# A change to a kernel

A Trainium2 kernel in raw Bass. Each change is traced through the code before it is run; then its result is given, and at the end why.

## The inputs

From the reference program:

~~~python
D_MODEL = 1024
BATCH = 1
SEQ = 256
DEPTH = 2
N_MIXERS = 2
CONV_WIDTH = 31
SSM_GROUP = 16
SSM_GROUPS = D_MODEL // SSM_GROUP
SSM_STATE = 64
DT_MIN = 1e-3
DT_MAX = 1e-1
D_FF_DENSE = 2816
N_EXPERTS = 8
TOP_K = 2
D_FF_EXPERT = 3584
NORM_EPS = 1e-6
N_CONV_LAYERS = (DEPTH + 1) // 2
N_SSM_LAYERS = DEPTH // 2
kernel_name = "hybrid_conformer_s5_moe_adaln"
F32 = jnp.float32
~~~

The reference program's inputs, by name, type and shape:

~~~text
x: float32 [1, 256, 1024]
c: float32 [1, 1024]
mod_w: float32 [2, 1024, 6144]
mod_b: float32 [2, 6144]
norm1_g: float32 [2, 1024]
norm2_g: float32 [2, 1024]
conv_w_pw1: float32 [1, 1024, 2048]
conv_b_pw1: float32 [1, 2048]
conv_w_dw: float32 [1, 31, 1024]
conv_b_dw: float32 [1, 1024]
conv_ln_g: float32 [1, 1024]
conv_ln_b: float32 [1, 1024]
conv_w_pw2: float32 [1, 1024, 1024]
conv_b_pw2: float32 [1, 1024]
ssm_a_re: float32 [1, 64, 64]
ssm_a_im: float32 [1, 64, 64]
ssm_log_dt: float32 [1, 64]
ssm_b_re: float32 [1, 64, 64, 16]
ssm_b_im: float32 [1, 64, 64, 16]
ssm_c_re: float32 [1, 64, 16, 64]
ssm_c_im: float32 [1, 64, 16, 64]
ssm_d: float32 [1, 1024]
ssm_w_glu: float32 [1, 1024, 2048]
ssm_b_glu: float32 [1, 2048]
ffn_w_gate: float32 [1, 1024, 2816]
ffn_w_up: float32 [1, 1024, 2816]
ffn_w_down: float32 [1, 2816, 1024]
moe_w_router: float32 [1, 1024, 8]
moe_b_router: float32 [1, 8]
moe_w_gate: float32 [1, 8, 1024, 3584]
moe_w_up: float32 [1, 8, 1024, 3584]
moe_w_down: float32 [1, 8, 3584, 1024]
final_norm_g: float32 [1024]
~~~

## The kernel

This version passes the check below. Parts that the changes do not touch are left out, as marked.

~~~python
from contextlib import ExitStack
import numpy as np
import concourse.bass as bass
from concourse import mybir
F32 = mybir.dt.float32
F32R = mybir.dt.float32r
I32 = mybir.dt.int32
ACT = mybir.ActivationFunctionType
ALU = mybir.AluOpType
AX = mybir.AxisListType
P = 128
D, T, DEPTH = 1024, 256, 2
KC = D // P
TB = T // P
TAPS = 31
GROUPS, GC, NS = 64, 16, 64
TILES = GROUPS * NS // P
FD, FE, NE = 2816, 3584, 8
# ... lines 19 to 57 stand in the diff
def expert_halves():
    out = []
# ... lines 60 to 64 left out
HALVES = expert_halves()
# ... lines 66 to 70 left out
HW = 2048
# ... lines 72 to 77 left out
MAX_ITEMS = NE + 3
# ... lines 79 to 83 left out
ROWS = {}
# ... lines 85 to 93 left out
        ROWS[_n] = (_tile, _r, _k)
        _r += _k
ROW_TILES = [96, 128, TAPS * KC - 128, 112, 96]
def trunk(nc, x, c, mod_w, mod_b, norm1_g, norm2_g, w_pw1, b_pw1, w_dw, b_dw, ln_g, ln_b, w_pw2,
# ... lines 98 to 100 left out
    with ctx:
        BASE = 16512
        def at(name, shape, offset, dtype=F32):
            return nc.alloc_sbuf_tensor_at(name, shape, dtype, offset=BASE + offset)
        def sem(name):
            return ctx.enter_context(nc.semaphore(name))
        KB = 1024
        ring = at("ring", [P, RAW_SLOTS * HW], 0)
        LOW = 80 * KB
        bbT = [at(f"bbT_{n}", [P, KC, P], LOW + 4 * KB * n) for n, _ in enumerate("ri")]
        cT = [at(f"cT_{n}", [P, KC, P], LOW + 8 * KB + 4 * KB * n) for n, _ in enumerate("ri")]
        modacc = at("modacc", [P, 2, 512], LOW + 16 * KB)
# ... lines 113 to 116 left out
        B = 112 * KB
        x_tok = at("x_tok", [P, TB, D], B)
        PAD = T + TAPS - 1
        upad = at("upad", [P, KC, PAD], B + 8 * KB)
        conv = at("conv", [P, KC, T], B + 17 * KB + 512)
        rows = at("rows", [P, len(ROW_TILES), P], B + 26 * KB)
# ... lines 123 to 138 left out
        hT = at("hT", [P, KC, T], 176 * KB)
        yT = at("yT", [P, KC, T], 184 * KB)
        xe_hi = at("xe_hi", [P, KC, P], 176 * KB, F32R)
        xe_lo = at("xe_lo", [P, KC, P], 180 * KB, F32R)
        hh = at("hh", [P, 2, 4, P], 184 * KB, F32R)
        hl = at("hl", [P, 2, 4, P], 188 * KB, F32R)
        M = 192 * KB
        ident = at("ident", [P, P], M)
        ones = at("ones", [P, P], M + 512)
# ... lines 148 to 159 stand in the diff
        tmp = at("tmp", [P, 2, 512], M + 11072)
        silu_g = at("silu_g", [P, 512], M + 11072)
        hid_e = at("hid_e", [P, 512], M + 13120)
        rt = at("rt", [P, 12, TB, NE], M + 4256)
        tri = at("tri", [P, P], M + 6976)
        iota_s = at("iota_s", [P, P], M + 6976 + 512)
        wr = at("wr", [P, KC, NE], B)
        R = M + 15168
        logit = at("logit", [P, TB, NE], R)
        items = at("items", [P, MAX_ITEMS + 1, 4], R + 64)
# ... lines 170 to 174 left out
        ldt_rows = at("ldt_rows", [P, 4], R + 416)
        psum = [ctx.enter_context(nc.psum_tensor(f"bank{n}", [P, 512], F32)) for n in range(8)]
        def col(name, i=0):
            tile, r, _ = ROWS[name]
            return cols[:, tile, r + i:r + i + 1]
        def colv(name, i, n):
            tile, r, _ = ROWS[name]
            return cols[:, tile, r + i:r + i + n]
        def dw(tap, kc):
            r = tap * KC + kc
            return cols[:, 1 + r // P, r % P:r % P + 1]
        def early(n, parts):
            s = slot_of(n)
            return ring[:, s * 4096:(s + 1) * 4096].rearrange("p (k n) -> p k n", k=parts)
        x_in, rows_in, s5_in, wr_in, fg_in, out_done = (
            sem(n) for n in ("x_in", "rows_in", "s5_in", "wr_in", "fg_in", "out_done"))
        arr = [sem(f"arr{n}") for n in range(EARLY_SLOTS)]
# ... lines 192 to 201 stand in the diff
        pair_done, sig_ready, pair_used = sem("pair_done"), sem("sig_ready"), sem("pair_used")
        conv_ready, mean_sum, cent_ready = sem("conv_ready"), sem("mean_sum"), sem("cent_ready")
# ... lines 204 to 210 stand in the diff
        act_own, pool_own = sem("act_own"), sem("pool_own")
        ones_pad = sem("ones_pad")
        bu_done, bu_used, scan_ready, prod_d, prod_p, prod_used, ys_pre, z_ready = (
            sem(n) for n in ("bu_done", "bu_used", "scan_ready", "prod_d", "prod_p", "prod_used",
                             "ys_pre", "z_ready"))
        log_done, rank_done, mask_ready, diag_ready, g2_done = (
            sem(n) for n in ("log_done", "rank_done", "mask_ready", "diag_ready", "g2_done"))
        tok_t, tok_c, exp2_in, exp2 = sem("tok_t"), sem("tok_c"), sem("exp2_in"), sem("exp2")
        items_ready, g2row_ready = sem("items_ready"), sem("g2row_ready")
        raw_in = [sem(f"raw_in{n}") for n in range(RAW_SLOTS)]
        hi_ready, lo_ready, hi_used, lo_used = (sem(n) for n in ("hi_ready", "lo_ready", "hi_used", "lo_used"))
        s_ready, he_ready, t_done, hh_ready, hl_ready = (
            sem(n) for n in ("s_ready", "he_ready", "t_done", "hh_ready", "hl_ready"))
        yx_ready, comb_done, comb_used = (sem(n) for n in ("yx_ready", "comb_done", "comb_used"))
        sel_ready, selg_ready, selg_t, selgT_ready = (sem(n) for n in ("sel_ready", "selg_ready", "selg_t", "selgT_ready"))
        gath_done, xh_ready, xl_ready = sem("gath_done"), sem("xh_ready"), sem("xl_ready")
        fin_var, fin_std, fin_ready = (sem(n) for n in ("fin_var", "fin_std", "fin_ready"))
        selgT_zero, now_ready, acc_half = sem("selgT_zero"), sem("now_ready"), sem("acc_half")
        block = ctx.enter_context(nc.Block())
# ... lines 230 to 254 stand in the diff
                    w = w_pw1 if kind == "pw1" else w_glu
                    for g in range(2):
                        src = w[0, :, g * D + i * 256:g * D + (i + 1) * 256]
                        sp.dma_start(early(n, KC)[:, :, g * 256:(g + 1) * 256],
                                     src.rearrange("(k p) n -> p k n", p=P)).then_inc(a, 16)
                elif kind == "gu":
# ... lines 261 to 264 left out
                elif kind == "pw2":
                    src = w_pw2[0, :, i * 512:(i + 1) * 512]
                    sp.dma_start(early(n, KC), src.rearrange("(k p) n -> p k n", p=P)).then_inc(a, 16)
                else:
                    src = w_down[0, i * 256:(i + 1) * 256, :]
                    sp.dma_start(early(n, 4)[:, 0:2, :], src.rearrange("(k p) n -> p k n", p=P)).then_inc(a, 16)
            def half(e, n):
                kind, j, h = HALVES[n]
                s = n % RAW_SLOTS
                e1 = bass.ds(e, 1)
                if kind == "D":
                    src = e_down[0, e1, j * 512 + h * 256:j * 512 + (h + 1) * 256, :]
                    src = src.rearrange("e (k p) n -> p (e k) n", p=P)
                    dst = ring[:, s * HW:(s + 1) * HW].rearrange("p (k n) -> p k n", k=2)
                else:
# ... lines 280 to 282 left out
                    dst = ring[:, s * HW:(s + 1) * HW].rearrange("p (k n) -> p k n", k=4)
# ... lines 284 to 315 left out
        def _(pool):
# ... lines 317 to 357 left out
            pool.wait_ge(pool_own, own + 1)
            pool.affine_select(out=tri[:, :], in_=tri[:, :], compare_op=ALU.is_ge, fill=0.0,
# ... lines 360 to 389 stand in the diff
                act.dma_start(craw[n][:, :, :], w[0].rearrange("g c s -> (g c) s").rearrange("(k p) s -> p k s", p=P)).then_inc(s5_in, 16)
            for n, k in enumerate(ROW_TILES):
                act.wait_ge(rows_t, 4 if n < 4 else 5)
# ... lines 393 to 402 stand in the diff
                    act.wait_ge(ready, first(kc))
                    act.activation(dst[:, kc, :], src[:, kc, :], ACT.Square).then_inc(sq_ready, 1)
            def root(k):
                act.wait_ge(var_ready, k + 1)
                act.activation(nrm[:, 1, :], nrm[:, 0, :], ACT.Sqrt).then_inc(std_ready, 1)
            def shifted(k, func, shift, src):
# ... lines 409 to 419 stand in the diff
                for n in range(KC):
                    act.wait_ge(pair_done, k0 + n + 1)
                    if k0 + n >= 2:
                        act.wait_ge(pair_used, k0 + n - 1)
                    act.activation(tmp[:, n % 2, 0:T], psum[4 + n % 2][:, T:2 * T], ACT.Sigmoid,
                                   bias=bias(n)).then_inc(sig_ready, 1)
            def s5_copies(ns):
                for n in ns:
                    act.wait_ge(blk_t, n + 1)
                    src = psum[n % 2][:, :].rearrange("p (k s) -> p k s", k=4)
                    dst = (bbT[n // 2] if n < 4 else cT[n // 2 - 2])[:, (n % 2) * 4:(n % 2) * 4 + 4, :]
# ... lines 431 to 439 stand in the diff
                if n >= 2:
                    act.wait_ge(h2_ready, n - 1)
                act.activation(tmp[:, n % 2, 0:T], psum[4 + n % 2][:, 0:T], ACT.Identity,
                               scale=mc(0, G1, n), bias=ab[:, 2, n:n + 1]).then_inc(pw2_tmp, 1)
            squares(hT, sq, h2_ready, lambda kc: kc + 1)
# ... lines 445 to 455 left out
            for b in range(FBLOCKS):
                for f in (2 * b, 2 * b + 1):
                    act.wait_ge(gu_done, f + 1)
# ... lines 459 to 473 stand in the diff
            squares(hT, sq_late, h4_ready, lambda kc: kc + 1)
            root(4)
            shifted(4, ACT.Identity, lambda kc: mc(1, SH2, kc), yT)
            act.wait_ge(exp2_in, 1)
            act.activation(rt[:, 4, :, 1], rt[:, 4, :, 0], ACT.Exp).then_inc(exp2, 1)
            for n in range(8):
                act.wait_ge(tok_t, n + 1)
                src = psum[n % 4][:, :]
                dst = (acc if n < 4 else y_tok)[:, (n // 2) % 2, (n % 2) * 512:(n % 2) * 512 + 512]
                act.activation(dst, src, ACT.Copy).then_inc(tok_c, 1)
            for n in range(2):
                act.wait_ge(g2_done, n + 1)
                act.activation(g2_row[:, n * 512:(n + 1) * 512], psum[4 + n][:, :], ACT.Copy).then_inc(g2row_ready, 1)
            for g in range(2):
                act.wait_ge(gath_done, g + 1)
                act.activation(xe_hi[:, 4 * g:4 * g + 4, :], psum[7][:, :].rearrange("p (k s) -> p k s", k=4),
                               ACT.Copy).then_inc(xh_ready, 1)
            act.wait_ge(items_ready, 1)
            total = act.value_load(count_i[0:1, 0:1], min_val=NE, max_val=MAX_ITEMS)
            with act.Fori(0, total) as i:
                for n in range(NH):
# ... lines 495 to 512 left out
                    if g is not None:
                        act.wait_ge(gath_done, i * 2 + g + 3)
                        act.activation(xe_hi[:, 4 * g:4 * g + 4, :],
                                       psum[7][:, :].rearrange("p (k s) -> p k s", k=4),
                                       ACT.Copy).then_inc(xh_ready, 1)
# ... lines 518 to 528 left out
        def _(v):
            links = [0]
            def link(ins):
                links[0] += 1
                ins.then_inc(chain, 1)
                v.wait_ge(chain, links[0])
            v.wait_ge(rows_in, 16 * len(ROWS))
            for g in range(2):
# ... lines 537 to 542 stand in the diff
                link(v.tensor_reduce(masks[:, g:g + 1], idv[:, g], axis=AX.XY, op=ALU.add))
            for g in range(2):
# ... lines 545 to 576 left out
            def variance(k, waited, sums):
                v.wait_ge(sum_ready, k + 1)
                v.tensor_scalar(nrm[:, 0, :], psum[7][:, 0:T], 1.0 / D, EPS, ALU.mult, ALU.add).then_inc(var_ready, 1)
# ... lines 580 to 584 left out
                link(v.scalar_tensor_tensor(nrm[:, 1, :], nrm[:, 1, :], 1.5, nrm[:, 2, :], ALU.add, ALU.mult))
            def scaled(dst, src, gain):
# ... lines 587 to 596 stand in the diff
                v.scalar_tensor_tensor(ab[:, o, :], mc(l, m), 1.0, colv(name, l * KC, KC),
                                       ALU.add, ALU.mult).then_inc(ab_ready, 1)
# ... lines 599 to 627 left out
            for n in range(2):
# ... lines 629 to 639 stand in the diff
                v.wait_ge(sig_ready, n + 1)
# ... lines 641 to 655 stand in the diff
            link(v.tensor_scalar(nrm[:, 2, :], psum[7][:, 0:T], 1.0 / D, None, ALU.mult))
            for kc in range(KC):
                v.tensor_tensor(conv[:, kc, :], conv[:, kc, :], nrm[:, 2, :], ALU.subtract).then_inc(cent_ready, 1)
            variance(1, None, None)
            rsqrt(1)
            scaled(conv, conv, lambda kc: col("ln_g", kc))
            for n in range(KC):
                v.wait_ge(pw2_tmp, n + 1)
                v.tensor_tensor(hT[:, n, :], hT[:, n, :], tmp[:, n % 2, 0:T], ALU.add).then_inc(h2_ready, 1)
            v.wait_ge(ab_ready, 3)
# ... lines 666 to 692 stand in the diff
                    if f >= 4:
# ... lines 694 to 704 stand in the diff
                    link(v.scalar_tensor_tensor(tabc[:, made, :], iota_t[:, :], sp5[:, 13, i:i + 1],
                                                tabs[:, made, :], ALU.mult, ALU.subtract))
                    link(v.scalar_tensor_tensor(tabc[:, made, :], iota_t[:, :], sp5[:, 14, i:i + 1],
# ... lines 708 to 723 stand in the diff
            v.wait_ge(tab_ready, TILES)
            ta, tb_ = tmp[:, 0, :], tmp[:, 1, :]
            for b in range(NB):
# ... lines 727 to 757 left out
                if b % 4 == 1 and b > 1:
                    mm = b // 4 - 1
                    v.wait_ge(prod_used, 4 * mm + 4)
                    for k in range(2):
                        kc = 2 * mm + k
                        v.scalar_tensor_tensor(yT[:, kc, :], yT[:, kc, :], col("ssm_d", kc),
                                               psum[4 + mm % 2][:, k * T:(k + 1) * T], ALU.mult, ALU.add).then_inc(ys_pre, 1)
            v.wait_ge(prod_used, NB)
            for k in range(2):
# ... lines 767 to 772 stand in the diff
                                       tmp[:, n % 2, 0:T], ALU.add, ALU.mult).then_inc(pair_used, 1)
                v.wait_ge(pair_used, KC + n + 1)
                v.scalar_tensor_tensor(hT[:, n, :], tmp[:, n % 2, T:2 * T], mc(1, G1, n), hT[:, n, :],
# ... lines 776 to 783 left out
            v.wait_ge(log_done, TB)
# ... lines 785 to 914 left out
        def _(pe):
            mm = nc.tensor.matmul
            pe.wait_ge(consts, 2)
            pe.wait_ge(rows_ready, 1)
            for n, k in enumerate(ROW_TILES):
                nc.tensor.transpose(psum[0 if n < 4 else 1][:, (n % 4) * P:(n % 4) * P + k], rows[0:k, n, :],
                                    ident[0:k, 0:k]).then_inc(rows_t, 1)
            pe.wait_ge(x_in, 32)
            for n in range(4):
                if n >= 2:
                    pe.wait_ge(h_ready, n - 1)
# ... lines 926 to 932 stand in the diff
                for kc in range(KC):
                    pe.wait_ge(ready, base + kc + 1)
                    ins = mm(psum[7][:, 0:T], ones[:, :], src[:, kc, :], start=kc == 0, stop=kc == KC - 1)
                ins.then_inc(done, 1)
            def pairs(kind, k0, ready):
                for n in range(KC):
                    t = WHERE[(kind, n // 2)]
                    if n % 2 == 0:
                        pe.wait_ge(arr[slot_of(t)], arrived_count(t))
# ... lines 942 to 944 left out
                    for kc in range(KC):
                        if n == 0:
                            pe.wait_ge(ready, kc + 1 if k0 == 0 else KC)
                        mm(psum[4 + n % 2][:, 0:T], w[:, kc, (n % 2) * P:(n % 2) * P + P], yT[:, kc, :],
                           start=kc == 0, stop=kc == KC - 1)
                    for kc in range(KC):
                        o = 256 + (n % 2) * P
# ... lines 952 to 987 stand in the diff
                    pe.wait_ge(blk_c, n - 1)
                src = bblk[n // 2] if n < 4 else cblk[n // 2 - 2]
                for k in range(4):
                    kc = (n % 2) * 4 + k
# ... lines 992 to 997 stand in the diff
            for n in range(KC):
                t = WHERE[("pw2", n // 4)]
                if n % 4 == 0:
                    pe.wait_ge(arr[slot_of(t)], arrived_count(t))
# ... lines 1002 to 1004 left out
                for kc in range(KC):
                    if n == 0:
                        pe.wait_ge(y_ready, KC + kc + 1)
# ... lines 1008 to 1011 left out
            def down(b):
                t = WHERE[("down", b)]
                pe.wait_ge(arr[slot_of(t)], arrived_count(t))
                w = early(t, 4)
# ... lines 1016 to 1022 stand in the diff
                                 hid[:, f % 4, :], start=f == 0 and n % 2 == 0, stop=f == 2 * FBLOCKS - 1,
                                 skip_group_check=True)
                    ins.then_inc(down_used, 1)
            for b in range(FBLOCKS):
                t = WHERE[("gu", b)]
                pe.wait_ge(arr[slot_of(t)], arrived_count(t))
                w = early(t, KC)
                for k in range(2):
# ... lines 1031 to 1033 left out
                    for g in range(2):
                        for kc in range(KC):
                            if f == 0 and g == 0:
                                pe.wait_ge(y_ready, 2 * KC + kc + 1)
                            o = g * 256 + k * P
# ... lines 1039 to 1050 stand in the diff
                if b >= 2:
                    pe.wait_ge(bu_used, b - 1)
                for k in range(2):
                    kc = 2 * m + k
                    pe.wait_ge(y_ready, 3 * KC + kc + 1)
# ... lines 1056 to 1060 left out
            def c_products(b):
                m, qq = b // 4, b % 4
                if qq == 0 and m >= 2:
                    pe.wait_ge(ys_pre, 2 * (m - 1))
                pe.wait_ge(prod_d, 2 * b + 2)
                pe.wait_ge(prod_p, 2 * b + 2)
                for k in range(2):
                    kc = 2 * m + k
                    for t in range(4):
                        ins = mm(psum[4 + m % 2][32 * qq:32 * qq + 32, k * T:(k + 1) * T],
                                 cT[t // 2][:, kc, 32 * qq:32 * qq + 32], prod[:, t, k, :],
                                 start=t == 0, stop=t == 3)
                ins.then_inc(prod_used, 1)
            b_products(0)
# ... lines 1075 to 1082 stand in the diff
                for kc in range(KC):
                    pe.wait_ge(y_ready, 4 * KC + kc + 1)
                    mm(psum[6][:, 64 * tb:64 * tb + NE], yT[:, kc, tb * P:(tb + 1) * P], wr[:, kc, :],
                       start=kc == 0, stop=False)
                mm(psum[6][:, 64 * tb:64 * tb + NE], ones[0:1, :], brow[0:1, :], start=False, stop=True).then_inc(log_done, 1)
# ... lines 1088 to 1101 left out
            mm(psum[6][:, 256:256 + NE], ones[:, :], rt[:, 2, 1, :], start=False, stop=True).then_inc(rank_done, 1)
# ... lines 1103 to 1128 left out
            def product(i, n):
                kind, j, h = HALVES[n]
# ... lines 1131 to 1140 left out
                else:
                    if n == 0:
                        pe.wait_ge(xl_ready, i * 2 + 2)
                    bank = psum[(0 if kind == "G" else 2) + j % 2]
# ... lines 1145 to 1199 left out
def kernel(**inputs):
# ... lines 1201 to 1206 left out
    for name in _INS:
        a = _np.ascontiguousarray(inputs[name])
        arrays[f"in_{name}_dram"] = a
        args.append(nc.dram_tensor(f"in_{name}_dram", a.shape, _mybir.dt.from_np(a.dtype),
                                   kind="ExternalInput").ap())
# ... lines 1212 to 1215 left out
~~~

## The check

Each version is built for the chip and then run in the instruction-level simulator with its race detector on. The run must end, and the outputs must be finite and agree with the reference within bounds. A version can fail by a data race, a semaphore race, a deadlock, NaN or inf, wrong values, a read of memory that it has not written, or a refusal by the build. The simulator fills memory that was never written with NaN and refuses most reads of bytes that still belong to an earlier tile.

## Change 1, to the kernel above

~~~diff
--- before.py
+++ after.py
@@ -19,39 +19,41 @@
 FBLOCKS = FD // 256
 EPS = 1e-6
 EARLY_SLOTS = 5
-MODS_AT = [0, 2, 1, 2, 1, 2, 1, 2, 1, 1, 1]
 SH1, SC1, G1, SH2, SC2, G2 = range(6)
+MOD_ORDER = [(0, SC1), (0, SH1), (0, G1), (0, SC2), (0, SH2), (0, G2),
+             (1, SC1), (1, SH1), (1, G1), (1, SC2), (1, SH2), (1, G2)]
+CONV_MODS, FFN_MODS, S5_MODS = 2, 6, 8
+FFN_MOD_BLOCKS = (2, 4, 6, 8)
 def early_stream():
-    tiles = [("mod", (0, v, h), "pe") for v in (SC1, SH1) for h in range(2)]
-    tiles += [("pw1", q, "pe") for q in range(4)]
-    tiles += [("mod", (0, v, h), "pe") for v in (G1, SC2, SH2) for h in range(2)]
-    tiles += [("pw2", q, "pe") for q in range(2)]
-    late = [("mod", (l, v, h), "dve") for l, v in
-            ((0, G2), (1, SC1), (1, SH1), (1, G1), (1, SC2), (1, SH2), (1, G2)) for h in range(2)]
+    mods = [("mod", 2 * k + h) for k in range(len(MOD_ORDER)) for h in range(2)]
+    tiles = mods[:2 * CONV_MODS]
+    tiles += [("pw1", q) for q in range(4)]
+    tiles += mods[2 * CONV_MODS:2 * FFN_MODS]
+    tiles += [("pw2", q) for q in range(2)]
+    late = mods[2 * FFN_MODS:2 * S5_MODS]
     for b in range(FBLOCKS):
-        tiles.append(("gu", b, "pe"))
+        tiles.append(("gu", b))
+        if b in FFN_MOD_BLOCKS:
+            tiles.append(late.pop(0))
         if b:
-            tiles.append(("down", b - 1, "pe"))
-        tiles += [late.pop(0) for _ in range(MODS_AT[b])]
-    tiles.append(("down", FBLOCKS - 1, "pe"))
-    tiles += [("glu", q, "pe") for q in range(4)]
+            tiles.append(("down", b - 1))
+    tiles.append(("down", FBLOCKS - 1))
+    tiles += mods[2 * S5_MODS:]
+    tiles += [("glu", q) for q in range(4)]
     assert not late
     return tiles
 STREAM = early_stream()
 SHIFT = -len(STREAM) % EARLY_SLOTS
-WHERE = {(k, i): n for n, (k, i, _) in enumerate(STREAM)}
+WHERE = {(k, i): n for n, (k, i) in enumerate(STREAM)}
 DMAS_OF = {"mod": 1, "pw1": 2, "pw2": 1, "gu": 2, "down": 1, "glu": 2}
 def slot_of(n):
     return (n + SHIFT) % EARLY_SLOTS
 def arrived_count(n):
     return 16 * sum(DMAS_OF[STREAM[m][0]] for m in range(n + 1) if slot_of(m) == slot_of(n))
-LATE_MODS = [i for k, i, who in STREAM if who == "dve"]
-EARLY_MODS = [i for k, i, who in STREAM if k == "mod" and who == "pe"]
 def consumed(n):
-    kind, i, who = STREAM[n]
-    if kind == "mod":
-        return ("modacc_ready", LATE_MODS.index(i) + 1) if who == "dve" else ("modp", EARLY_MODS.index(i) + 1)
-    return {"pw1": ("pair_done", 2 * i + 2), "glu": ("pair_done", KC + 2 * i + 2),
+    kind, i = STREAM[n]
+    return {"mod": ("mod_part", i + 1),
+            "pw1": ("pair_done", 2 * i + 2), "glu": ("pair_done", KC + 2 * i + 2),
             "pw2": ("pw2_done", 4 * i + 4), "gu": ("gu_done", 2 * i + 2),
             "down": ("down_used", 2 * i + 2)}[kind]
 FT = FE // 512
@@ -148,12 +150,16 @@
         cols = at("cols", [P, len(ROW_TILES), P], M + 1024)
         modc = at("modc", [P, DEPTH * 6, KC], M + 3584)
         ab = at("ab", [P, 8, KC], M + 3968)
-        cond = at("cond", [P, KC], M + 4224)
+        cond = at("cond", [P, KC, 32], B + 61 * KB)
+        cond_late = at("cond_late", [P, KC, 32], M + 1024 + 512)
+        sum_col = at("sum_col", [P, 1], M + 4224)
+        modraw = at("modraw", [P, DEPTH * 6, KC], M + 15616)
         sp5 = at("sp5", [P, 20, TILES], M + 4256)
         sp5i = at("sp5i", [P, TILES], M + 6816, I32)
         masks = at("masks", [P, 4], M + 6944)
         iota_t = at("iota_t", [P, T], M + 6976)
         nrm = at("nrm", [P, 3, T], M + 8000)
+        modacc_s5 = at("modacc_s5", [P, 512], M + 8000)
         sel = at("sel", [P, TB, P], M + 8000)
         selg = at("selg", [P, TB, P], M + 9024)
         selgT = at("selgT", [P, T], M + 10048)
@@ -192,10 +198,10 @@
         consts = sem("consts")
         rows_ready = sem("rows_ready")
         rows_t, cols_ready = sem("rows_t"), sem("cols_ready")
-        cond_ready = sem("cond_ready")
+        cond_ready, sum_col_ready = sem("cond_ready"), sem("sum_col_ready")
         x_t, h_ready = sem("x_t"), sem("h_ready")
-        modp, modc_ready = sem("modp"), sem("modc_ready")
-        modacc_ready = sem("modacc_ready")
+        mod_part, mod_acc, mod_sum, mod_raw, modc_ready = (
+            sem(n) for n in ("mod_part", "mod_acc", "mod_sum", "mod_raw", "modc_ready"))
         ab_ready = sem("ab_ready")
         sq_ready, sum_ready, var_ready, std_ready = (sem(n) for n in ("sq_ready", "sum_ready", "var_ready", "std_ready"))
         raw_ready, y_ready = sem("raw_ready"), sem("y_ready")
@@ -204,7 +210,7 @@
         pw2_done, pw2_tmp, h2_ready = sem("pw2_done"), sem("pw2_tmp"), sem("h2_ready")
         gu_done, gsil, hid_ready, down_used = (sem(n) for n in ("gu_done", "gsil", "hid_ready", "down_used"))
         h3_ready, h4_ready = sem("h3_ready"), sem("h4_ready")
-        chain = sem("chain")
+        chain, tap = sem("chain"), sem("tap")
         blk_ready, blk_t, blk_c = sem("blk_ready"), sem("blk_t"), sem("blk_c")
         trig_in, trig, trig_out = sem("trig_in"), sem("trig"), sem("trig_out")
         rnd_ready, frac_ready, sin_ready, tab_ready = (sem(n) for n in ("rnd_ready", "frac_ready", "sin_ready", "tab_ready"))
@@ -230,25 +236,53 @@
         S5_TABLE_ORDER = [(2 * m + k) * 4 + q for m in range(4) for q in range(4) for k in range(2)]
         TABLES_AT = [0, 4, 4] + [3] * 8
         NB = 16
-        MOD_ORDER = [(0, SC1), (0, SH1), (0, G1), (0, SC2), (0, SH2),
-                     (0, G2), (1, SC1), (1, SH1), (1, G1), (1, SC2), (1, SH2), (1, G2)]
-        PE_MODS = 5
-        MOD_BANK = [6, 3, 6, 2, 3, 7, 6, 7, 6, 7, 6, 7]
+        def mod_place(m):
+            if m < 2 * FFN_MODS:
+                return psum[3 + 3 * (m % 2)], psum[2], modacc[:, m % 2, :].rearrange("p (a n) -> p a n", a=2)
+            if m < 2 * S5_MODS:
+                return psum[6], psum[7], tmp[:, :, T:2 * T]
+            return psum[6], psum[7], modacc_s5[:, :].rearrange("p (a n) -> p a n", a=2)
         def mc(l, v, kc=None):
             a = modc[:, l * 6 + v, :]
             return a if kc is None else a[:, kc:kc + 1]
-        CONSUMED = {"modacc_ready": modacc_ready, "modp": modp, "pair_done": pair_done,
+        CONSUMED = {"mod_part": mod_part, "pair_done": pair_done,
                     "pw2_done": pw2_done, "gu_done": gu_done, "down_used": down_used}
+        dwr = w_dw[0].rearrange("t (k p) -> (t k) p", p=P)
+        row_srcs = {
+            "mod_b": mod_b.rearrange("l (k p) -> (l k) p", p=P),
+            "dw_lo": dwr[0:P, :], "dw_hi": dwr[P:TAPS * KC, :],
+            "c": c.rearrange("a (k p) -> (a k) p", p=P),
+            "norm1_g": norm1_g.rearrange("l (k p) -> (l k) p", p=P),
+            "norm2_g": norm2_g.rearrange("l (k p) -> (l k) p", p=P),
+            "b_pw1": b_pw1.rearrange("a (k p) -> (a k) p", p=P),
+            "b_dw": b_dw.rearrange("a (k p) -> (a k) p", p=P),
+            "ln_g": ln_g.rearrange("a (k p) -> (a k) p", p=P),
+            "ln_b": ln_b.rearrange("a (k p) -> (a k) p", p=P),
+            "b_pw2": b_pw2.rearrange("a (k p) -> (a k) p", p=P),
+            "ssm_d": ssm_d.rearrange("a (k p) -> (a k) p", p=P),
+            "b_glu": b_glu.rearrange("a (k p) -> (a k) p", p=P),
+            "a_re": a_re[0].rearrange("(i g) s -> i (g s)", g=2),
+            "a_im": a_im[0].rearrange("(i g) s -> i (g s)", g=2),
+            "log_dt": log_dt[0].rearrange("(i g) -> i g", g=2),
+        }
+        ROW_NAMES = sorted(ROWS, key=lambda name: name != "c")
+        def load_rows(eng, names):
+            for name in names:
+                tile, r, k = ROWS[name]
+                dst = ldt_rows[r:r + k, 0:2] if name == "log_dt" else rows[r:r + k, tile, :]
+                eng.dma_start(dst, row_srcs[name]).then_inc(rows_in, 16)
         @block.sync
         def _(sp):
-            for n, (kind, i, who) in enumerate(STREAM):
+            sp.dma_start(x_tok[:, 0, :], x[0, 0:P, :]).then_inc(x_in, 16)
+            load_rows(sp, ROW_NAMES[1::2])
+            for n, (kind, i) in enumerate(STREAM):
                 prev = n - EARLY_SLOTS
                 if prev >= 0:
                     name, count = consumed(prev)
                     sp.wait_ge(CONSUMED[name], count)
                 a = arr[slot_of(n)]
                 if kind == "mod":
-                    l, v, h = i
+                    (l, v), h = MOD_ORDER[i // 2], i % 2
                     src = mod_w[l, :, v * D + h * 512:v * D + (h + 1) * 512]
                     sp.dma_start(early(n, KC), src.rearrange("(k p) n -> p k n", p=P)).then_inc(a, 16)
                 elif kind in ("pw1", "glu"):
@@ -360,30 +394,8 @@
                                base=0, pattern=[[1, P]], channel_multiplier=-1).then_inc(consts, 1)
         @block.scalar
         def _(act):
-            for tb in range(TB):
-                act.dma_start(x_tok[:, tb, :], x[0, tb * P:(tb + 1) * P, :]).then_inc(x_in, 16)
-            dwr = w_dw[0].rearrange("t (k p) -> (t k) p", p=P)
-            srcs = {
-                "mod_b": mod_b.rearrange("l (k p) -> (l k) p", p=P),
-                "dw_lo": dwr[0:P, :], "dw_hi": dwr[P:TAPS * KC, :],
-                "c": c.rearrange("a (k p) -> (a k) p", p=P),
-                "norm1_g": norm1_g.rearrange("l (k p) -> (l k) p", p=P),
-                "norm2_g": norm2_g.rearrange("l (k p) -> (l k) p", p=P),
-                "b_pw1": b_pw1.rearrange("a (k p) -> (a k) p", p=P),
-                "b_dw": b_dw.rearrange("a (k p) -> (a k) p", p=P),
-                "ln_g": ln_g.rearrange("a (k p) -> (a k) p", p=P),
-                "ln_b": ln_b.rearrange("a (k p) -> (a k) p", p=P),
-                "b_pw2": b_pw2.rearrange("a (k p) -> (a k) p", p=P),
-                "ssm_d": ssm_d.rearrange("a (k p) -> (a k) p", p=P),
-                "b_glu": b_glu.rearrange("a (k p) -> (a k) p", p=P),
-                "a_re": a_re[0].rearrange("(i g) s -> i (g s)", g=2),
-                "a_im": a_im[0].rearrange("(i g) s -> i (g s)", g=2),
-                "log_dt": log_dt[0].rearrange("(i g) -> i g", g=2),
-            }
-            for name, (tile, r, k) in ROWS.items():
-                w = 2 if name == "log_dt" else P
-                act.dma_start(rows[r:r + k, tile, 0:w] if name != "log_dt" else ldt_rows[64:96, 0:2],
-                              srcs[name]).then_inc(rows_in, 16)
+            load_rows(act, ROW_NAMES[0::2])
+            act.dma_start(x_tok[:, 1, :], x[0, P:2 * P, :]).then_inc(x_in, 16)
             for n, w in enumerate((b_re, b_im)):
                 act.dma_start(braw[n][:, :, :], w[0].rearrange("g s c -> (g s) c").rearrange("(i p) c -> p i c", p=P)).then_inc(s5_in, 16)
             for n, w in enumerate((c_re, c_im)):
@@ -393,10 +405,11 @@
                 act.activation(cols[:, n, 0:k], psum[0 if n < 4 else 1][:, (n % 4) * P:(n % 4) * P + k],
                                ACT.Copy).then_inc(cols_ready, 1)
             act.wait_ge(cols_ready, 4)
-            act.activation(cond[:, :], colv("c", 0, KC), ACT.Silu).then_inc(cond_ready, 1)
+            act.activation(cond[:, :, :], colv("c", 0, KC).unsqueeze(2).broadcast_to([P, KC, 32]),
+                           ACT.Silu).then_inc(cond_ready, 1)
             for n in range(4):
                 act.wait_ge(x_t, n + 1)
-                act.activation(hT[:, 2 * n:2 * n + 2, :], psum[2 + n % 2][:, :].rearrange("p (k t) -> p k t", k=2),
+                act.activation(hT[:, 2 * n:2 * n + 2, :], psum[4 + n % 2][:, :].rearrange("p (k t) -> p k t", k=2),
                                ACT.Copy).then_inc(h_ready, 1)
             def squares(src, dst, ready, first):
                 for kc in range(KC):
@@ -409,11 +422,24 @@
                 for kc in range(KC):
                     act.wait_ge(raw_ready, k * KC + kc + 1)
                     act.activation(yT[:, kc, :], src[:, kc, :], func, bias=shift(kc)).then_inc(y_ready, 1)
+            def mod_copy(m):
+                act.wait_ge(mod_part, m + 1)
+                bank, _, dst = mod_place(m)
+                if m >= 2:
+                    act.wait_ge(mod_sum, m - 1)
+                act.activation(dst, bank[:, :].rearrange("p (a n) -> p a n", a=2), ACT.Copy).then_inc(mod_acc, 1)
+            def mod_vector(k):
+                act.wait_ge(mod_sum, 2 * k + 2)
+                act.activation(modraw[:, k, :], mod_place(2 * k)[1][:, 0:KC], ACT.Copy).then_inc(mod_raw, 1)
             squares(hT, sq, h_ready, lambda kc: kc // 2 + 1)
             root(0)
             act.wait_ge(trig_in, 1)
             act.activation(sp5[:, 11, :], sp5[:, 8, :], ACT.Sin).then_inc(trig, 1)
             act.activation(sp5[:, 12, :], sp5[:, 8, :], ACT.Sin, scale=0.5).then_inc(trig, 1)
+            for k in range(CONV_MODS):
+                mod_copy(2 * k)
+                mod_copy(2 * k + 1)
+                mod_vector(k)
             act.wait_ge(modc_ready, 2)
             shifted(0, ACT.Identity, lambda kc: mc(0, SH1, kc), yT)
             def sigmoids(k0, bias):
@@ -431,9 +457,14 @@
                     act.activation(dst, src, ACT.Copy).then_inc(blk_c, 1)
             sigmoids(0, lambda n: col("b_pw1", KC + n))
             s5_copies(range(8))
+            for k in range(CONV_MODS, FFN_MODS):
+                mod_copy(2 * k)
+                mod_copy(2 * k + 1)
+                mod_vector(k)
             squares(conv, sq, cent_ready, lambda kc: kc + 1)
             root(1)
             shifted(1, ACT.Silu, lambda kc: col("ln_b", kc), conv)
+            act.activation(cond_late[:, :, :], cond[:, :, :], ACT.Copy).then_inc(cond_ready, 1)
             act.wait_ge(ab_ready, 3)
             for n in range(KC):
                 act.wait_ge(pw2_done, n + 1)
@@ -459,15 +490,27 @@
                     if f >= 2:
                         act.wait_ge(hid_ready, f - 1)
                     act.activation(tmp[:, f % 2, 0:T], psum[4 + f % 2][:, 0:T], ACT.Silu).then_inc(gsil, 1)
+                if b in FFN_MOD_BLOCKS:
+                    m = 2 * FFN_MODS + FFN_MOD_BLOCKS.index(b)
+                    mod_copy(m)
                 for _ in range(TABLES_AT[b]):
                     sin_tables(made)
                     made += 1
+                if b in FFN_MOD_BLOCKS and m % 2:
+                    mod_vector(m // 2)
             squares(hT, sq, h3_ready, lambda kc: kc + 1)
             root(3)
             shifted(3, ACT.Identity, lambda kc: mc(1, SH1, kc), yT)
-            for kc in range(KC):
-                act.wait_ge(ys_pre, kc + 1)
-                act.activation(yT[:, kc, :], yT[:, kc, :], ACT.Gelu_apprx_tanh).then_inc(z_ready, 1)
+            kc = 0
+            for b in range(NB):
+                if b % 2 == 0:
+                    mod_copy(2 * S5_MODS + b // 2)
+                    if b % 4 == 2:
+                        mod_vector(S5_MODS + b // 4)
+                for _ in range(2 * (b in (5, 9, 13)) + 2 * (b == NB - 1)):
+                    act.wait_ge(ys_pre, kc + 1)
+                    act.activation(yT[:, kc, :], yT[:, kc, :], ACT.Gelu_apprx_tanh).then_inc(z_ready, 1)
+                    kc += 1
             sigmoids(KC, lambda n: col("b_glu", KC + n))
             act.dma_start(wr[:, :, :], w_router[0].rearrange("(k p) e -> p k e", p=P)).then_inc(wr_in, 16)
             act.dma_start(brow[:, :], b_router).then_inc(wr_in, 16)
@@ -537,6 +580,7 @@
                 ins = v.tensor_copy(rows[64:96, 4, g * NS:(g + 1) * NS],
                                     ldt_rows[64:96, g:g + 1].broadcast_to([32, NS]))
             ins.then_inc(rows_ready, 1)
+            v.memset(sum_col[:, :], 1.0 / 32).then_inc(sum_col_ready, 1)
             v.wait_ge(consts, 2)
             idv = ident[:, :].rearrange("p (a g c) -> p g a c", g=2, c=GC)
             for g in range(2):
@@ -587,10 +631,10 @@
                 for kc in range(KC):
                     v.scalar_tensor_tensor(dst[:, kc, :], src[:, kc, :], gain(kc), nrm[:, 1, :],
                                            ALU.mult, ALU.mult).then_inc(raw_ready, 1)
-            def mod_evac(k):
+            def mod_bias(k):
                 l, m = MOD_ORDER[k]
-                v.wait_ge(modp, 2 * k + 2)
-                v.tensor_tensor(mc(l, m), psum[MOD_BANK[k]][:, 0:KC], colv("mod_b", (l * 6 + m) * KC, KC),
+                v.wait_ge(mod_raw, k + 1)
+                v.tensor_tensor(mc(l, m), modraw[:, k, :], colv("mod_b", (l * 6 + m) * KC, KC),
                                 ALU.add).then_inc(modc_ready, 1)
                 v.wait_ge(modc_ready, k + 1)
             def gain_cols(o, l, m, name):
@@ -629,11 +673,11 @@
                 for g in range(2):
                     v.tensor_scalar(cblk[n][:, :, g * NS:(g + 1) * NS], craw[n][:, :, :],
                                     masks[:, 2 * n + g:2 * n + g + 1], None, ALU.mult).then_inc(blk_ready, 1)
-            mod_evac(0)
+            mod_bias(0)
             gain_cols(0, 0, SC1, "norm1_g")
             v.wait_ge(ab_ready, 1)
             scaled(yT, hT, lambda kc: ab[:, 0, kc:kc + 1])
-            mod_evac(1)
+            mod_bias(1)
             v.wait_ge(ones_pad, 1)
             v.wait_ge(x_t, 4)
             for n in range(KC):
@@ -641,15 +685,17 @@
                 v.scalar_tensor_tensor(upad[:, n, TAPS - 1:PAD], psum[4 + n % 2][:, 0:T], col("b_pw1", n),
                                        tmp[:, n % 2, 0:T], ALU.add, ALU.mult).then_inc(pair_used, 1)
                 v.wait_ge(pair_used, n + 1)
-                link(v.tensor_scalar(conv[:, n, :], upad[:, n, 0:T], dw(0, n), col("b_dw", n), ALU.mult, ALU.add))
-                for k in range(1, TAPS):
-                    ins = v.scalar_tensor_tensor(conv[:, n, :], upad[:, n, k:k + T], dw(k, n),
-                                                 conv[:, n, :], ALU.mult, ALU.add)
-                    if k < TAPS - 1:
-                        link(ins)
-                ins.then_inc(conv_ready, 1)
-            for k in (2, 3, 4):
-                mod_evac(k)
+                even, odd = conv[:, n, :], tmp[:, n % 2, T:2 * T]
+                v.tensor_scalar(even, upad[:, n, 0:T], dw(0, n), col("b_dw", n), ALU.mult, ALU.add).then_inc(tap, 1)
+                v.tensor_scalar(odd, upad[:, n, 1:1 + T], dw(1, n), None, ALU.mult).then_inc(tap, 1)
+                for k in range(2, TAPS):
+                    o = odd if k % 2 else even
+                    v.wait_ge(tap, n * TAPS + k - 1)
+                    v.scalar_tensor_tensor(o, upad[:, n, k:k + T], dw(k, n), o, ALU.mult, ALU.add).then_inc(tap, 1)
+                v.wait_ge(tap, (n + 1) * TAPS)
+                v.tensor_tensor(even, even, odd, ALU.add).then_inc(conv_ready, 1)
+            for k in range(CONV_MODS, FFN_MODS):
+                mod_bias(k)
             v.tensor_tensor(ab[:, 2, :], mc(0, G1), colv("b_pw2", 0, KC), ALU.mult).then_inc(ab_ready, 1)
             gain_cols(1, 0, SC2, "norm2_g")
             v.wait_ge(mean_sum, 1)
@@ -666,27 +712,7 @@
             variance(2, None, None)
             rsqrt(2)
             scaled(yT, hT, lambda kc: ab[:, 1, kc:kc + 1])
-            mods = [i for k, i, w in STREAM if w == "dve"]
-            done_mods = [0]
-            def mod_tile():
-                m = done_mods[0]
-                done_mods[0] += 1
-                n = WHERE[("mod", mods[m])]
-                w = early(n, KC)
-                v.wait_ge(arr[slot_of(n)], arrived_count(n))
-                if m >= 2:
-                    v.wait_ge(modp, 2 * PE_MODS + m - 1)
-                dst = modacc[:, m % 2, :]
-                link(v.tensor_scalar(dst, w[:, 0, :], cond[:, 0:1], None, ALU.mult))
-                for kc in range(1, KC):
-                    ins = v.scalar_tensor_tensor(dst, w[:, kc, :], cond[:, kc:kc + 1], dst, ALU.mult, ALU.add)
-                    if kc < KC - 1:
-                        link(ins)
-                    else:
-                        ins.then_inc(modacc_ready, 1)
             made = 0
-            v.wait_ge(cond_ready, 1)
-            evacs = 0
             for b in range(FBLOCKS):
                 for f in (2 * b, 2 * b + 1):
                     v.wait_ge(gsil, f + 1)
@@ -694,11 +720,6 @@
                         v.wait_ge(down_used, f - 3)
                     v.tensor_tensor(hid[:, f % 4, :], psum[4 + f % 2][:, T:2 * T], tmp[:, f % 2, 0:T],
                                     ALU.mult).then_inc(hid_ready, 1)
-                while evacs < done_mods[0] // 2:
-                    mod_evac(PE_MODS + evacs)
-                    evacs += 1
-                for _ in range(MODS_AT[b]):
-                    mod_tile()
                 for _ in range(TABLES_AT[b]):
                     i = S5_TABLE_ORDER[made]
                     v.wait_ge(rnd_ready, made + 1)
@@ -708,16 +729,14 @@
                                                 tabc[:, made, :], ALU.mult, ALU.add))
                     v.tensor_scalar(tabc[:, made, :], tabc[:, made, :], -0.5, 0.5, ALU.max, ALU.min).then_inc(frac_ready, 1)
                     made += 1
-            while evacs < 7:
-                mod_evac(PE_MODS + evacs)
-                evacs += 1
+            for k in range(FFN_MODS, S5_MODS):
+                mod_bias(k)
             gain_cols(3, 1, SC1, "norm1_g")
-            gain_cols(4, 1, SC2, "norm2_g")
             v.wait_ge(down_used, 2 * FBLOCKS)
             for n in range(KC):
                 v.scalar_tensor_tensor(hT[:, n, :], psum[n // 2][:, (n % 2) * T:(n % 2) * T + T], mc(0, G2, n),
                                        hT[:, n, :], ALU.mult, ALU.add).then_inc(h3_ready, 1)
-            v.wait_ge(ab_ready, 5)
+            v.wait_ge(ab_ready, 4)
             variance(3, None, None)
             rsqrt(3)
             scaled(yT, hT, lambda kc: ab[:, 3, kc:kc + 1])
@@ -767,6 +786,10 @@
                 kc = 6 + k
                 v.scalar_tensor_tensor(yT[:, kc, :], yT[:, kc, :], col("ssm_d", kc),
                                        psum[5][:, k * T:(k + 1) * T], ALU.mult, ALU.add).then_inc(ys_pre, 1)
+            for k in range(S5_MODS, len(MOD_ORDER)):
+                mod_bias(k)
+            gain_cols(4, 1, SC2, "norm2_g")
+            v.wait_ge(ab_ready, 5)
             for n in range(KC):
                 v.wait_ge(sig_ready, KC + n + 1)
                 v.scalar_tensor_tensor(tmp[:, n % 2, T:2 * T], psum[4 + n % 2][:, 0:T], col("b_glu", n),
@@ -926,7 +949,7 @@
                 for k in range(2):
                     for tb in range(TB):
                         kc = 2 * n + k
-                        ins = nc.tensor.transpose(psum[2 + n % 2][:, k * T + tb * P:k * T + (tb + 1) * P],
+                        ins = nc.tensor.transpose(psum[4 + n % 2][:, k * T + tb * P:k * T + (tb + 1) * P],
                                                   x_tok[:, tb, kc * P:(kc + 1) * P], ident[:, :])
                 ins.then_inc(x_t, 1)
             def sums(base, ready, src, done):
@@ -952,36 +975,41 @@
                         ins = mm(psum[4 + n % 2][:, T:2 * T], w[:, kc, o:o + P], yT[:, kc, :],
                                  start=kc == 0, stop=kc == KC - 1)
                     ins.then_inc(pair_done, 1)
-            def mod_columns(k):
-                l, m = MOD_ORDER[k]
-                for h in range(2):
-                    n = WHERE[("mod", (l, m, h))]
-                    pe.wait_ge(arr[slot_of(n)], arrived_count(n))
-                    w = early(n, KC)
-                    for o in range(4):
-                        for kc in range(KC):
-                            ins = mm(psum[MOD_BANK[k]][:, 4 * h + o:4 * h + o + 1],
-                                     w[:, kc, o * P:(o + 1) * P], cond[:, kc:kc + 1],
-                                     start=kc == 0, stop=kc == KC - 1)
-                    ins.then_inc(modp, 1)
+            def mod_partial(m):
+                n = WHERE[("mod", m)]
+                bank = mod_place(m)[0]
+                pe.wait_ge(arr[slot_of(n)], arrived_count(n))
+                if m >= 2:
+                    pe.wait_ge(mod_acc, m - 1 if 2 <= m < 2 * FFN_MODS else m)
+                w, cc = early(n, KC), cond if m < 2 * FFN_MODS else cond_late
+                for first in (True, False):
+                    for j in range(4):
+                        kc = 2 * j + (not first)
+                        ins = mm(bank[32 * j:32 * j + 32, :], cc[:, kc, :], w[:, kc, :],
+                                 start=first, stop=not first)
+                ins.then_inc(mod_part, 1)
             def mod_sums(m):
-                k, h = PE_MODS + m // 2, m % 2
-                if h == 0:
-                    pe.wait_ge(modc_ready, k - 1)
-                pe.wait_ge(modacc_ready, m + 1)
+                _, bank, part = mod_place(m)
+                k, h = m // 2, m % 2
+                if k and h == 0:
+                    pe.wait_ge(mod_raw, k)
+                pe.wait_ge(mod_acc, m + 1)
                 for o in range(4):
-                    ins = mm(psum[MOD_BANK[k]][:, 4 * h + o:4 * h + o + 1], modacc[:, h, o * P:(o + 1) * P],
-                             ones[:, 0:1], start=True, stop=True)
-                ins.then_inc(modp, 1)
+                    ins = mm(bank[:, 4 * h + o:4 * h + o + 1], part[:, o // 2, (o % 2) * P:(o % 2) * P + P],
+                             sum_col[:, :], start=True, stop=True)
+                ins.then_inc(mod_sum, 1)
+            def mod_tiles(first, last):
+                mod_partial(first)
+                for m in range(first, last):
+                    if m + 1 < last:
+                        mod_partial(m + 1)
+                    mod_sums(m)
             sums(0, sq_ready, sq, sum_ready)
             pe.wait_ge(cond_ready, 1)
-            mod_columns(0)
+            pe.wait_ge(sum_col_ready, 1)
+            mod_tiles(0, 2 * CONV_MODS)
             pe.wait_ge(h_ready, 4)
-            mod_columns(1)
             pairs("pw1", 0, y_ready)
-            pe.wait_ge(modc_ready, 2)
-            for k in (2, 3, 4):
-                mod_columns(k)
             pe.wait_ge(blk_ready, 8)
             for n in range(8):
                 if n >= 2:
@@ -992,6 +1020,7 @@
                     a = src[:, 4 * kc:4 * kc + 4, :].rearrange("p i c -> p (i c)") if n < 4 else src[:, kc, :]
                     ins = nc.tensor.transpose(psum[n % 2][:, k * P:(k + 1) * P], a, ident[:, :])
                 ins.then_inc(blk_t, 1)
+            mod_tiles(2 * CONV_MODS, 2 * FFN_MODS)
             sums(0, conv_ready, conv, mean_sum)
             pe.wait_ge(cent_ready, 1)
             sums(KC, sq_ready, sq, sum_ready)
@@ -1016,7 +1045,7 @@
                 for k in range(2):
                     f = 2 * b + k
                     if f == 0:
-                        pe.wait_ge(modc_ready, PE_MODS)
+                        pe.wait_ge(mod_raw, FFN_MODS)
                     pe.wait_ge(hid_ready, f + 1)
                     for n in range(KC):
                         ins = mm(psum[n // 2][:, (n % 2) * T:(n % 2) * T + T], w[:, k, n * P:(n + 1) * P],
@@ -1039,12 +1068,17 @@
                             ins = mm(psum[4 + f % 2][:, g * T:(g + 1) * T], w[:, kc, o:o + P], yT[:, kc, :],
                                      start=kc == 0, stop=kc == KC - 1)
                     ins.then_inc(gu_done, 1)
-                for m in range(sum(MODS_AT[:max(b - 1, 0)]), sum(MODS_AT[:b])):
-                    mod_sums(m)
+                if b in FFN_MOD_BLOCKS:
+                    m = 2 * FFN_MODS + FFN_MOD_BLOCKS.index(b)
+                    pe.wait_ge(cond_ready, 2)
+                    pe.wait_ge(var_ready, 3)
+                    mod_partial(m)
                 if b:
                     down(b - 1)
-            mod_sums(sum(MODS_AT) - 1)
+                if b in FFN_MOD_BLOCKS:
+                    mod_sums(m)
             down(FBLOCKS - 1)
+            pe.wait_ge(mod_raw, S5_MODS)
             sums(3 * KC, sq_ready, sq, sum_ready)
             def b_products(b):
                 m, qq = b // 4, b % 4
@@ -1075,8 +1109,15 @@
             for b in range(NB):
                 if b + 1 < NB:
                     b_products(b + 1)
+                if b % 2 == 0:
+                    if b == 0:
+                        pe.wait_ge(y_ready, 4 * KC)
+                    mod_partial(2 * S5_MODS + b // 2)
                 c_products(b)
+                if b % 2 == 0:
+                    mod_sums(2 * S5_MODS + b // 2)
             pairs("glu", KC, z_ready)
+            pe.wait_ge(mod_raw, len(MOD_ORDER))
             sums(4 * KC, sq_ready, sq_late, sum_ready)
             pe.wait_ge(wr_in, 32)
             for tb in range(TB):
~~~

### Trace

1. Hunks in order.
- Stream: mods numbered 0..23, split 4 / 8 / 4 / 8; `consumed` uses `mod_part`.
- Tiles: `cond` becomes [P,8,32] at B+61K; new `cond_late`, `sum_col`, `modraw`, `modacc_s5`.
- Semaphores: `mod_part/mod_acc/mod_sum/mod_raw`, `sum_col_ready`, `tap`; `modp`, `modacc_ready` removed.
- `mod_place`: partial banks 3/6 then 6, sum banks 2 then 7.
- Row loads are split over SP and ACT.
- ACT: broadcast Silu, hT copies from banks 4/5, `mod_copy`, `mod_vector`, gelu interleaved.
- DVE: `mod_bias`, two-chain conv taps, the odd chain in `tmp` upper half; `mod_tile` removed.
- PE: x transposes to banks 4/5, `mod_partial`, `mod_sums`, new waits.

2. Space. `modraw` is 12*8*4 = 384 bytes at M+15616, ending at M+16000. `ldt_rows` ends at M+15168+432 = M+15600, so there is no overlap. The absolute end is 16512+196608+16000 = 229120, below 229376. `sum_col` occupies M+4224..4228; `sp5` starts at M+4256. `cond` occupies 173K..174K, below hT at 176K; its neighbours from the lines 123-138 are left out.

3. Does `cond_late` (M+1536..2560) destroy live bytes? It is `cols` tiles 1 and 2. ROW_TILES gives these 128 and 248-128 = 120 rows, exactly the taps read by `dw`. The ACT copy follows `shifted(1, ...)`, which waits on `raw_ready` from `scaled(conv...)`, issued on DVE after `mean_sum`, hence after every `conv_ready`. All tap reads are past. PE reads the copy after `pe.wait_ge(cond_ready, 2)`.

4. Arithmetic. Quadrant j sums kc = 2j and 2j+1, replicated over 32 rows because lhsT is 32 equal columns. `mod_sums` contracts 128 partitions with 1/32: 32*(sum of 4 partials)/32, the full product. Column o takes part[:, o//2, (o%2)*128..], which is element o*128 of the 512. Output columns 4h+o cover 0..7. Correct.

5. Are four groups open in one bank a fault? They lie in partitions 0-31, 32-63, 64-95 and 96-127. The Trainium skill's PSUM page states that groups in different quadrants of one bank are independent and that `first_mm` clears only the quadrants written. So start for j=1 spares j=0. All use the full 128 rows, so no two row tiles meet. `c_products` uses the same 32-row output form. In `mod_sums` each column is a single start matmul; clearing bits leaves the other columns' data.

6. Partial banks. m=0 goes to bank 3, m=1 to bank 6; m=2 waits `mod_acc` 1, so copy 0 is done; m=11 waits 10, so copy 9 (bank 6) is done. From m=12 all use bank 6: m=12 waits 12, so copy 11 is done; m=23 waits 23. Each reuse follows its reader.

7. Copy destinations. For m<12, two halves; copy m waits `mod_sum` m-1, so sums m-2 is done. For m=13 the single buffer `tmp[:, :, T:2*T]` needs sums 12 finished, yet the wait is only `mod_sum` 12, meaning sums 0..11. Is that a race? Copy 13 also waits `mod_part` 14, and PE issues sums(12) at the end of block 2, before partial(13) in block 4. The skill's TensorE page says matmuls complete in program order, so `mod_part` 14 implies sums 12 has read its data. S5 is the same: sums(16) at b=0 precedes partial(17) at b=2. That closes it.

8. Other users of those bytes. The FFN Silu uses `tmp[:, f % 2, 0:T]`, so the upper half is free after conv. `ta, tb_` come after `mod_bias(7)`, which waits `mod_raw` 8. `modacc_s5` covers `nrm[:,0:2]`; PE waits `y_ready` 4*KC = 32 before partial(16), and y_ready 32 follows all `raw_ready` of `scaled(yT...)` for norm 3, the last nrm read. The next nrm write, `variance(4)`, needs `sums(4 * KC)`, issued after `mod_raw` 12. Whether the scan touches nrm is in lines left out.

9. Sum banks. Bank 2 with h=0 waits `mod_raw` k. The first `down` waits `mod_raw` 6, so banks 2 and 3 are free. Bank 7: `var_ready` 3 follows DVE's read of norm 2; `mod_raw` 8 precedes `sums(3 * KC)`; `y_ready` 32 precedes sums(16). No collision remains on the printed accesses.

10. Early deadlock. PE: p0, p1, s0, p2 (acc 1), s1, p3 (acc 2), s2 (raw 1), s3. ACT: c0, c1, v0 (sum 2), c2 (part 3, sum 1), c3, v1. s2 needs v0, which needs s1, already issued. Mods 4..11 come after the s5 transposes on PE and after `s5_copies` on ACT; DVE reaches `mod_bias(2)` after conv, and PE needs no conv output in between. The stream order equals PE order: mods 0-3, pw1, mods 4-11, pw2, gu.

11. FFN. Block 2: stream gu2, mod12, down1; PE does the same. ACT does silu 4 and 5, then copy 12; PE runs down(1), then sums(12) on `mod_acc` 13. Block 4: copy 13, tables, `mod_vector(6)` on `mod_sum` 14. Block 6: sums(14) waits `mod_raw` 7, already issued. Block 8 ends at m=15.

12. S5. ACT copies 16..23 at b=0..14; vectors at b=2, 6, 10, 14 give k=8..11. Gelus: two each at 5, 9, 13, 15 = 8. At b=5 ACT needs ys_pre 2, DVE needs `prod_used` 4, and PE finishes c_products(3) before needing copy 19 at b=6. At b=4 sums(18) waits `mod_raw` 9, given at b=2. At b=8 partial(20) needs copy 19, after the b=5 gelus. No cycle.

13. Conv taps. For n=0, k=2 waits tap 1 (tap 0 done); k=30 waits 29; the add waits 31. For n=7, k=2 waits 218 = 217+1; the last is 248. All are DVE increments in order. Buffer `odd` of n is rewritten at n+2, after the chain of n+1 has been waited through.

14. Gains. `ab_ready` counts: gain 0 → 1, ab2 → 2, gain 1 → 3, gain 3 → 4, gain 4 → 5; the waits 3, 4, 5 match. mc(0,G2) is k=5, biased before h3; mc(1,G1) is k=8, biased before the GLU loop.

15. Loads. 16 names, 8 per queue; DVE waits the full `16 * len(ROWS)`, and `x_in` waits 32 in total. `log_dt` lands at r:r+k of `ldt_rows`, taken with `rows[64:96, 4...]` as 64..96.

16. Forecast: no fault found. The riskiest access is copy 13 onto the single `tmp` buffer, closed by `mod_part` m+1 behind sums(m-1) on PE. Residual risk is the left-out neighbours of `cond` and `modacc`, and the group check over the interleaved quadrants. The version should pass.

Verdict before the run: it passes the check (chance of passing: 82 in 100).

### Result

The version passed the check.

## Why change 1 passed

A near version deadlocked:

~~~text
DeadlockException: Deadlock detected!
simulate(): machine quiescent with 30 timeline(s) still parked — deadlock:
  core 0 I-1289: parked on SemWait { wait: SyncWait { sync_type: semaphore, id: 149, ant_name: Some("blk_t"), wait_mode: sem_ge_imm, wait_value: Some(1), wait_reg: None }, receive_overhead_ns: 8 }
  core 0 I-167: parked on SemWait { wait: SyncWait { sync_type: semaphore, id: 119, ant_name: Some("mod_part"), wait_mode: sem_ge_imm, wait_value: Some(7), wait_reg: None }, receive_overhead_ns: 0 }
[cut]
~~~

From that version to this one:

~~~diff
--- before.py
+++ after.py
@@ -1011,5 +1011,4 @@
             pe.wait_ge(h_ready, 4)
             pairs("pw1", 0, y_ready)
-            mod_tiles(2 * CONV_MODS, 2 * FFN_MODS)
             pe.wait_ge(blk_ready, 8)
             for n in range(8):
@@ -1022,4 +1021,5 @@
                     ins = nc.tensor.transpose(psum[n % 2][:, k * P:(k + 1) * P], a, ident[:, :])
                 ins.then_inc(blk_t, 1)
+            mod_tiles(2 * CONV_MODS, 2 * FFN_MODS)
             sums(0, conv_ready, conv, mean_sum)
             pe.wait_ge(cent_ready, 1)
~~~

The change could most easily break where PE and ACT must serve the s5 transposes and mods 4 to 11 in the same order. ACT runs `s5_copies(range(8))` and only then the `mod_copy` calls for `range(CONV_MODS, FFN_MODS)`. PE matches it: `.then_inc(blk_t, 1)` comes before `mod_tiles(2 * CONV_MODS, 2 * FFN_MODS)`.

The near version put that `mod_tiles` call straight after `pairs("pw1", 0, y_ready)`. PE could issue partials 4 and 5, which wait for `mod_acc` 3 and 4, both given by the first four copies. Then `mod_sums(4)` waits for `mod_acc` 5, that is copy 4. ACT reaches copy 4 only after `act.wait_ge(blk_t, n + 1)`, and the transposes that raise `blk_t` stood behind `mod_sums(4)` on PE.

The message fits: one instruction is parked on `blk_t` 1, likely ACT's first s5 copy. Another is parked on `mod_part` 7, likely the load queue waiting for mod 6 to be consumed, since six partials had run. PE's own wait is not in the lines shown.

The rule comes from the code: each engine's waits block everything behind them on that engine, so two engines that hand work to each other must take the items in compatible order.

On a chip. No chip run of this version is shown, and a pass in the simulator leaves that open.

The trace in hindsight. The forecast was right. Step 10 decided it: "Mods 4..11 come after the s5 transposes on PE and after `s5_copies` on ACT" is the order whose reversal deadlocked the near version. Step 16 ranked copy 13 as riskiest instead; its closure in step 7 holds, since sums 12 precede partial 13 on PE and copy 13 waits `mod_part` 14.

The recount agrees: byte end 229120, tap waits 218 and 248, copies 16 to 23, `ab_ready` 3, 4, 5.

Steps 2, 8, 15 and 16 rested partly on left-out lines: the neighbours of `cond` and `modacc`, the scan's use of `nrm`, and the `ROWS` layout. The pass settles those doubts, and that of the group check, for the simulator only.

To carry over. When a producer's work is inserted between existing hand-offs of two in-order engines, write both engines' sequences side by side and check that no wait on one stands ahead of the increment that the other needs first.
